# A change to a kernel

A Trainium2 kernel in raw Bass. Each change is traced through the code before it is run; then its result is given, and at the end why.

## The inputs

From the reference program:

~~~python
D_MODEL = 1024
BATCH = 1
SEQ = 256
DEPTH = 2
N_MEM = 256
EPS = 1e-6
DA_HEADS = 8
DA_HEAD_DIM = 64
DA_V_DIM = 2 * DA_HEAD_DIM
DA_WIDTH = DA_HEADS * DA_V_DIM
DA_QK_COLS = DA_HEADS * 2 * DA_HEAD_DIM
DA_LAMBDA_STD = 0.1
Q_BLOCK = 128
SSM_EXPAND = 2
SSM_INNER = SSM_EXPAND * D_MODEL
SSM_HEAD_DIM = 64
SSM_HEADS = SSM_INNER // SSM_HEAD_DIM
SSM_GROUPS = 4
SSM_STATE = 128
SSM_CONV = 5
SSM_CHUNK = 128
SSM_BC_COLS = SSM_GROUPS * SSM_STATE
SSM_CONV_CH = SSM_INNER + 2 * SSM_BC_COLS
SSM_DT_COLS = 2 * SSM_HEADS
DT_MIN = 0.001
DT_MAX = 0.1
XA_HEADS = 4
XA_HEAD_DIM = D_MODEL // XA_HEADS
XA_WIDTH = XA_HEADS * XA_HEAD_DIM
N_BRANCH = 3
GATE_COLS = N_BRANCH * D_MODEL
IN_SIZES = (DA_QK_COLS, DA_QK_COLS, DA_WIDTH, SSM_INNER, SSM_CONV_CH, SSM_DT_COLS, XA_WIDTH, GATE_COLS)
IN_COLS = sum(IN_SIZES)
BRANCH_IN = DA_WIDTH + SSM_INNER + XA_WIDTH
FFN_HIDDEN = -(-8 * D_MODEL // (3 * 256)) * 256
kernel_name = "hybrid_diffattn_bimamba2_memxattn_encoder"
~~~

The reference program's inputs, by name, type and shape:

~~~text
x: float32 [1, 256, 1024]
mem: float32 [1, 256, 1024]
mix_norm_g: float32 [2, 1024]
w_in: float32 [2, 1024, 12352]
da_lambda_q1: float32 [2, 64]
da_lambda_k1: float32 [2, 64]
da_lambda_q2: float32 [2, 64]
da_lambda_k2: float32 [2, 64]
da_subln_g: float32 [2, 128]
ssm_conv_w: float32 [2, 5, 3072]
ssm_conv_b: float32 [2, 3072]
ssm_dt_bias: float32 [2, 2, 32]
ssm_A_log: float32 [2, 2, 32]
ssm_D: float32 [2, 32]
ssm_norm_g: float32 [2, 2048]
mem_norm_g: float32 [2, 1024]
w_mem_kv: float32 [2, 1024, 2048]
w_branch: float32 [2, 4096, 1024]
w_out: float32 [2, 1024, 1024]
ffn_norm_g: float32 [2, 1024]
w_ffn_in: float32 [2, 1024, 5632]
w_ffn_out: float32 [2, 2816, 1024]
final_norm_g: float32 [1024]
~~~

## The kernel

This version passes the check below. Parts that the changes do not touch are left out, as marked.

~~~python
import math
from contextlib import ExitStack
import concourse.bass as bass
from concourse import mybir
F32 = mybir.dt.float32
F32R = mybir.dt.float32r
BF16 = mybir.dt.bfloat16
U32 = mybir.dt.uint32
ACT = mybir.ActivationFunctionType
ALU = mybir.AluOpType
AX = mybir.AxisListType
P = 128
D = 1024
T = 256
NT = T // P
KT = D // P
DEPTH = 2
EPS = 1e-6
HEADS, HALF = 8, 4
DH = 64
XH = 4
SH, SG = 32, 4
HPG = SH // SG
INNER = 2 * D
CONV = 5
FFN = 2816
FT = FFN // P
DA_Q, DA_K, DA_V = 0, D, 2 * D
# ... lines 29 to 33 left out
CONV_T = (INNER + 2 * SG * P) // P
RING = 4
LOOKAHEAD = 3
UT = 2
UC = 512
def lambda_init(layer):
    return 0.8 - 0.6 * math.exp(-0.3 * layer)
def slope(head):
    return 2.0 ** (-(head + 1))
# ... lines 43 to 55 left out
GROUPS = layer_groups()
FIRST_UNIT = [sum(x[2] for x in GROUPS[:i]) for i in range(len(GROUPS))]
UNITS = sum(x[2] for x in GROUPS)
NGROUPS = len(GROUPS)
UNIT_GROUP = [i for i, x in enumerate(GROUPS) for _ in range(x[2])]
assert UNITS % RING == 0 and NGROUPS % 2 == 0
GI = {(x[0], x[1]): i for i, x in enumerate(GROUPS)}
N_FFN = FT // 2
LAST_OUT = FIRST_UNIT[GI["outb", 1]] + 1
CONV_ORDER = (4, 5, 0, 1, 2, 3)
DA_BANK = (3, 3, 3, 3)
XS_BANK = (0, 1, 0, 1, 0, 0, 0, 0)
SSM_BANK = (0, 1, 0, 1, 0, 1, 2, 3)
def layer_plan():
    plan = {engine: {} for engine in ("sp", "pe", "act", "dve", "pool")}
    def put(u, engine, kind, i=0):
        plan[engine].setdefault(u, []).append((kind, i))
    def first(kind, b):
        return FIRST_UNIT[GI[kind, b]]
    late = {("q", 0): 1, ("z", 0): 2, ("k", 1): 1, ("z", 2): 1, ("v", 0): 2, ("xbc", 1): 1, ("z", 3): 2}
    put(6, "dve", "mem_row")
    for g, (kind, b, units, _) in enumerate(GROUPS):
        if kind == "mk":
            put(FIRST_UNIT[g] + units + (2 if b == 0 else 1), "dve", "mk", g)
        if kind in ("mv", "xq", "q", "k", "v", "xbc", "z", "gate0", "gate1", "gate2"):
# ... lines 81 to 141 left out
        if j == HALF - 1:
            put(u + 8, "act", "da_root", half)
            put(u + 9, "dve", "da_norm", half)
            for q in range(2):
                at = u + ((11, 13), (11, 15))[half][q]
                put(at, "pe", "da_out", 2 * half + q)
                put(at + 1, "act", "da_high", 2 * half + q)
                put(at + 1, "dve", "da_low", 2 * half + q)
    x = [69 + 3 * i for i in range(4 * SG)]
    u = first("v", 1)
    put(u + 1, "dve", "cb_prod")
    put(u + 3, "pe", "cb_diag")
    put(u + 4, "dve", "d_gain")
    for g in range(SG):
        u = x[4 * g] + (-8, -5, -5, -6)[g]
        put(u, "pe", "cb", g)
        put(u + 1, "act", "cb_rows", g)
    for k in range(2 * SG):
        u = x[2 * k + 1]
        put(u + 2, "pool", "weigh", k)
        put(u + 5, "pool", "skip", k)
        put(u + 7, "pe", "off", k)
        put(u + 8, "dve", "join", k)
        put(u + 9, "dve", "gated", k)
# ... lines 166 to 222 left out
        put(u + 10 + 2 * b, "act", "mem_high", b)
        put(u + 10 + 2 * b, "dve", "mem_low", b)
    put(first("down", 1) + 9, "dve", "fin_bias")
    return plan
PLAN = layer_plan()
def pool_splits(u):
    u %= UNITS
    mixing = FIRST_UNIT[GI["xbc", 5]] <= u < FIRST_UNIT[GI["gate1", 1]]
    return u % 2 == 1 and u >= 2 * RING and not mixing
SIDE_USES = [29, 26, 30, 22]
PAR_LOADS, ROW_LOADS = 6, 7
FIN_ACT = 384
def build(nc, x, mem, mix_norm_g, w_in, lq1, lk1, lq2, lk2, subln_g, conv_w, conv_b, dt_bias, A_log, D_skip,
          ssm_norm_g, mem_norm_g, w_mem_kv, w_branch, w_out, ffn_norm_g, w_ffn_in, w_ffn_out, final_norm_g, out,
          side_uses):
    ctx = ExitStack()
    with ctx:
        def sb(name, cols, dtype=F32):
            return ctx.enter_context(nc.sbuf_tensor(name, [P, cols], dtype))
        def sem(name):
            return ctx.enter_context(nc.semaphore(name))
        xN_t = sb("xN", NT * D)
        hHL_t = sb("hHL", KT * 2 * T, F32R)
        with nc.sbuf_tensor("actHf", [P, 32 * T], F32) as actHf:
            pass
        actH_t = sb("actH", 32 * T, F32R)
        with nc.sbuf_tensor("actLf", [P, 32 * T], F32) as actLf:
# ... lines 250 to 253 left out
        regA, regB, scr = sb("regA", 6144), sb("regB", 6144), sb("scr", 6400)
# ... lines 255 to 259 left out
        dbias = sb("dbias", NT * T, BF16)
        ident = sb("ident", P)
        tri2 = sb("tri2", 2 * P, F32R)
        upR, loR, onesR = tri2[:, 0:P], tri2[:, P:2 * P], sb("onesR", P, F32R)
        cs_rows = nc.dram_tensor("cs_rows", (NT, 2 * SH, P), F32, kind="Internal").ap()
        mem_rows = nc.dram_tensor("mem_rows", (P, KT, T), F32, kind="Internal").ap()
        small = sb("small", 96)
        gmem = sb("gmem", 8 * DEPTH)
        junk = sb("junk", UC, BF16)
        def v3(ap, n):
            return ap.rearrange("p (a b) -> p a b", a=n)
        xN = v3(xN_t[:, :], NT)
        hHL = hHL_t[:, :].rearrange("p (k s t) -> p k s t", k=KT, s=2)
        hH, hL = hHL[:, :, 0, :], hHL[:, :, 1, :]
        actH, actL = v3(actH_t[:, :], 32), v3(actL_t[:, :], 32)
        raw = raw_t[:, :].rearrange("p (s k c) -> p s k c", s=RING, k=UT)
        wH = wH_t[:, :].rearrange("p (s k c) -> p s k c", s=RING, k=UT)
        wL = wL_t[:, :].rearrange("p (s k c) -> p s k c", s=RING, k=UT)
        DA_A, SSM_A, XA_A, MEM_A, MRG_A = 0, 8, 24, 24, 0
        mkT, mvN, xqT = v3(actHf[:, T * (SSM_A + 8):T * (SSM_A + 16)], KT), v3(regA[:, 2048:4096], NT), v3(regA[:, 4096:6144], KT)
        BT, CT = v3(regA[:, 0:1024], SG), v3(regA[:, 1024:2048], SG)
# ... lines 281 to 294 left out
        attT = v3(scr[:, 2048:2560], NT)
        yN = [v3(actLf[:, T * (SSM_A + 12):T * (SSM_A + 16)], HALF * NT), v3(actLf[:, T * (SSM_A + 8):T * (SSM_A + 12)], HALF * NT)]
        cin = v3(scr[:, 3584:4624], 4)
        xtmp = [v3(actLf[:, T * (SSM_A + 4 * i):T * (SSM_A + 4 * i + 4)], 4) for i in range(2)]
        def conv_tile(n):
            return (BT, CT)[n] if n < 2 else xtmp[n % 2]
        RF = [v3(regA[:, at:at + 512], 4) for at in (2048, 2560, 3072)]
        RB = [v3(regA[:, at:at + 512], 4) for at in range(3584, 5632, 512)]
        cb = [scr[:, 2560:3072], scr[:, 3072:3584]]
        cbprod = v3(regA[:, 4096:5120], SG)
        csT = scr[:, 4624:4752]
        ytmp = scr[:, 0:512]
        xsd = [scr[:, 512:1024], scr[:, 1024:1536]]
        xw = [regA[:, 5632:6144], scr[:, 1536:2048]]
        sg = scr[:, 5120:6144]
        sg1 = [sg, scr[:, 0:1024]]
        hid = scr[:, 0:512]
        gate, gate_corr, up_corr = sg[:, 0:512], sg[:, 512:1024], scr[:, 512:1024]
        gB = scr[:, 1024:2048]
        dtv, aN, cs, eo, wgt = (dts[:, P * i:P * (i + 1)] for i in range(5))
        lnd, dgain = aN, aN[:, 0:NT * SH]
        dt_e, dt_u, dt_x, dt_l, dt_c = (scr[:, P * i:P * (i + 1)] for i in range(5))
        dtT = scr[:, 640:896]
        ones = onesR[:, :].bitcast(F32)
# ... lines 319 to 321 left out
        r_dtb, r_A, r_D = lrow[:, 0:64], lrow[:, 64:128], lrow[:, 128:160]
        eps = small[:, 0:1]
        lam4, nlam2, sub2 = small[:, 2:6], small[:, 6:8], small[:, 8:10]
        ms, mr = small[:, 10:12], small[:, 12:14]
        mx = [small[:, 16 + 4 * i:20 + 4 * i] for i in range(2)]
        nmx = [small[:, 24 + 4 * i:28 + 4 * i] for i in range(2)]
        sm = [small[:, 32 + 4 * i:36 + 4 * i] for i in range(2)]
        rs = [small[:, 40 + 4 * i:44 + 4 * i] for i in range(2)]
        nl = [small[:, 48 + 2 * i:50 + 2 * i] for i in range(2)]
        ss, sr = small[:, 56:64], small[:, 64:72]
        s4, r4 = small[:, 72:76], small[:, 76:80]
        xsum, xr, xss = small[:, 80:82], small[:, 82:84], small[:, 84:88]
        PS = [ctx.enter_context(nc.psum_tensor(f"PS{i}", [P, 1024], F32)) for i in range(2)]
        SS = ctx.enter_context(nc.psum_tensor("S", [P, 2048], F32))
        S = [SS[:, 512 * i:512 * (i + 1)] for i in range(4)]
        par_in, row_in, x_in, stored = (sem(n) for n in ("par_in", "row_in", "x_in", "stored"))
        mem_in = [sem(f"mem_in{part}") for part in range(4)]
        mem_stored = sem("mem_stored")
        gain_in, gain_turned = sem("mem_gain_in"), sem("mem_gain_turned")
        raw_in = [sem(f"raw_in{s}") for s in range(RING)]
        h_done = [sem(f"h_done{s}") for s in range(RING)]
# ... lines 343 to 345 left out
        side_free = [sem(f"side_free{i}") for i in range(4)]
        tri_ready, ident_ready, ones_ready = sem("tri_ready"), sem("ident_ready"), sem("ones_ready")
        par_turned, lam_sum, lam_exp = (sem(n) for n in ("par_turned", "lam_sum", "lam_exp"))
        mem_diag, mem_bcast, mem_turned, mem_h, mem_ready, mem_std = (sem(n) for n in (
            "mem_diag", "mem_bcast", "mem_turned", "mem_h", "mem_ready", "mem_std"))
        x_half = sem("x_half")
        sq_done, sum_done, std_done, hn_done, h_turned, hh_done, h_ready = (sem("norm_" + n) for n in (
            "sq", "sum", "std", "scaled", "turned", "h", "ready"))
        f_turned, f_high, f_ready, f_sq, f_sum, f_std, f_diag, f_row = (sem("ffn_" + n) for n in (
            "turned", "h", "ready", "sq", "sum", "std", "diag", "row"))
        sp_pace, pe_pace = sem("sp_pace"), sem("pe_pace")
        xa_sc, xa_max, xa_exp, xa_p, xa_turned, xa_copied, xa_pv, xa_h, xa_y = (sem("xa_" + n) for n in (
            "sc", "max", "exp", "p", "turned", "copied", "pv", "h", "y"))
        bias_ready = sem("bias_ready")
        da_sc, da_max, da_exp, da_att, da_turned, da_copied, da_pv, da_sd, da_n, da_yt, da_h, da_y = (
            sem("da_" + n) for n in ("sc", "max", "exp", "att", "turned", "copied", "pv", "sd", "n",
                                     "yt", "h", "y"))
        conv_done, silu_done, xs_turned, xs_ready = (sem(n) for n in (
            "conv_done", "silu_done", "xs_turned", "xs_ready"))
        dt_copied, dt_turned, dt_abs, dt_exp, dt_u1, dt_ln, a_ready, cs_done, cs_sub, cs_exp, dt_ready = (sem(n) for n in (
            "dt_copied", "dt_turned", "dt_abs", "dt_exp", "dt_u1", "dt_ln", "a_ready", "cs_done", "cs_sub", "cs_exp", "dt_ready"))
        cb_done, cb_ready, diff_done, exp_done, m_done, diag_done = (sem("ssm_" + n) for n in (
            "cb", "cb_ready", "diff", "exp", "m", "diag"))
        rowf_in = [sem(f"rowf_in{b}") for b in range(len(RF))]
        rowb_in = [sem(f"rowb_in{b}") for b in range(len(RB))]
        cst_turned, cst_copied, cst_stored, log_done = (sem(n) for n in (
            "cst_turned", "cst_copied", "cst_stored", "dt_log"))
        base_ready, fwd_done = sem("dt_base"), sem("ssm_fwd")
        prod_done, cbdiag_done, dgain_done = sem("cb_prod"), sem("cb_diag"), sem("d_gain")
        xw_done, off_done, xsd_done, y_done, sd_done, n_done, yt_done, gh_done, ssm_y = (
            sem("ssm_" + n) for n in ("xw", "off", "xsd", "y", "sd", "n", "yt", "gh", "out"))
        sg_used, br_done = sem("sg_used"), sem("br_done")
        mrg_sum, mrg_turned, mrg_h, mrg_ready = (sem("mrg_" + n) for n in ("sum", "turned", "h", "ready"))
        corr_out, gate_scaled, gate_done, hid_done, hid_h, hid_ready = (sem(n) for n in (
            "corr_out", "gate_scaled", "gate_done", "hid_done", "hid_h", "hid_ready"))
        down_half = sem("down_half")
        fin_in, fin_sq, fin_bias, fin_x, fin_std, fin_rstd, fin_first, fin_second = (sem("fin_" + n) for n in (
            "in", "sq", "bias", "x", "std", "rstd", "first", "second"))
# ... lines 384 to 389 left out
        def cols(view, lay, k, col, n=UC):
            return view[lay, :, k:k + UT, col:col + n]
# ... lines 392 to 408 left out
        def use(lay, u):
            return lay * (UNITS // RING) + u // RING
        def dt_weights(slot):
            return wH[:, slot].rearrange("p k c -> p (k c)")[:, 0:512].rearrange("p (k c) -> p k c", k=4)
        def dt_raw(slot):
            return raw[:, slot].rearrange("p k c -> p (k c)")[:, 0:256].rearrange("p (k c) -> p k c", k=4)
        def halves(ap):
            return ap.rearrange("p (m s t) -> p m s t", m=2, s=2)
        def past_end(lay, u):
            return lay == DEPTH - 1 and u >= UNITS
        def used_after(lay, g):
            return lay * (NGROUPS // 2) + g // 2 + 2
        def wait_full(eng, lay, g):
            u = FIRST_UNIT[g] + GROUPS[g][2] - 1
            eng.wait_ge(unit_used[u % RING], use(lay, u) + 2)
        def wait_evacuated(eng, lay, kind, b):
            g = GI[kind, b]
            eng.wait_ge(psum_free[g % 2], used_after(lay, g))
        def each_step(engine, unit_fn, evac_fn, step_fn):
            u = 0
            while u < UNITS:
                g = UNIT_GROUP[u]
                c = u - FIRST_UNIT[g]
                unit_fn(u, g, c)
                if c == GROUPS[g][2] - 1:
                    evac_fn(g)
                for step in PLAN[engine].get(u, []):
                    step_fn(*step)
                u += 1
        def tick(i):
            return i // 4, i // 2 % 2, i % 2
        def landed(lay, i, bufs):
            return 16 * (len(range(i % len(bufs), 4 * SG, len(bufs))) * lay + i // len(bufs) + 1)
        block = ctx.enter_context(nc.Block())
        @block.sync
        def _(sp):
            def load_mem(part):
                q = slice(256 * part, 256 * (part + 1))
                sp.dma_start(memN[:, :, q], mem[0].rearrange("(t p) c -> p t c", p=P)[:, :, q]).then_inc(mem_in[part], 16)
# ... lines 448 to 477 left out
            def vector_load(j):
                vec = (conv_b, mix_norm_g, ffn_norm_g, ssm_norm_g)[j]
                src = vec.rearrange("l (c q) -> (l c) q", q=P)
                sp.dma_start(prm[vec_at[j]:vec_at[j] + src.shape[0], 2, :], src).then_inc(par_in, 16)
            def small_load(i):
# ... lines 483 to 497 left out
                else:
                    for at, n, v in (((0, 64, dt_bias.rearrange("l a b -> l (a b)")),
                                      (64, 64, A_log.rearrange("l a b -> l (a b)"))) if i == 5 else ((128, SH, D_skip),)):
                        sp.dma_start(rows3[:, :, at:at + n], v.partition_broadcast(P)).then_inc(row_in, 16)
            for lay in range(DEPTH):
                def step(lay, kind, i):
# ... lines 504 to 511 left out
                    elif kind == "mem_keep" and lay == 0:
                        for b in range(4):
                            sp.wait_ge(side_free[b], 2)
                        sp.dma_start(mem_rows, keep).then_inc(mem_stored, 16)
                    elif kind == "rows":
                        g, c, hf = tick(i)
                        if i == 0:
                            sp.wait_ge(cst_stored, 16 * lay + 16)
                            sp.wait_ge(xa_pv, XH * lay + XH)
                        elif i >= len(RF):
                            sp.wait_ge(diff_done, 16 * lay + i - len(RF) + 1)
                        if i == 1:
                            sp.sem_inc(sp_pace, 1)
                            sp.wait_ge(cbdiag_done, lay + 1)
                        elif i >= len(RB):
                            sp.wait_ge(diag_done, 16 * lay + i - len(RB) + 1)
                        sp.sem_inc(sp_pace, 1)
                        q = slice(HPG * g + 4 * hf, HPG * g + 4 * hf + 4)
                        sp.dma_start(RF[i % len(RF)], cs_rows[c, q, :].partition_broadcast(P)
                                     ).then_inc(rowf_in[i % len(RF)], 16)
                        q = slice(SH + HPG * g + 4 * hf, SH + HPG * g + 4 * hf + 4)
                        sp.dma_start(RB[i % len(RB)], cs_rows[c, q, :].partition_broadcast(P)
                                     ).then_inc(rowb_in[i % len(RB)], 16)
                def unit(u, g, c):
                    if lay or u:
                        load(lay, u + LOOKAHEAD)
# ... lines 538 to 545 left out
        def _(pe):
            side = [0, 0, 0, 0]
            def take(lay, bank):
                pe.wait_ge(side_free[bank], lay * side_uses[bank] + side[bank] + 1)
                side[bank] += 1
            def mm(o, l, r, first, last):
                return nc.tensor.matmul(o, l, r, start=first, stop=last, skip_group_check=True)
            def turn(dst, src):
                for k in range(2):
                    for t in range(NT):
                        at = T * k + P * t
                        ins = nc.tensor.transpose(dst[:, at:at + P], src(t, k), ident[:, :])
                return ins
            def mem_turn(b):
                pe.wait_ge(side_free[b], 1)
                pe.wait_ge(mem_in[b], 16)
                turn(S[b], lambda t, k: memN[:, t, P * (2 * b + k):P * (2 * b + k + 1)]).then_inc(mem_turned, 1)
# ... lines 563 to 567 left out
            def keep_busy(n):
                for _ in range(n):
                    mm(PS[1][:, 512:512 + 2 * P], onesR[:, :], tri2[:, :], True, True)
# ... lines 571 to 574 left out
            def operand(kind):
                if kind in ("mk", "mv"):
                    return actH, actL, MEM_A
                if kind.startswith("br"):
                    return actH, actL, {"br0": DA_A, "br1": SSM_A, "br2": XA_A}[kind]
                if kind == "out":
                    return actH, actL, MRG_A
                if kind == "outb":
                    return actH, actL, MRG_A + 4
                if kind == "down":
                    return actH, actL, 0
                return hH, hL, 0
            def wait_operand(lay, kind, b, c):
# ... lines 588 to 595 left out
                elif kind == "br2" and b == 0 and c == 0:
                    pe.wait_ge(xa_y, XH * lay + XH)
                elif kind == "br1" and b == 0 and c % 2 == 0:
                    pe.wait_ge(ssm_y, 8 * lay + c + 2)
# ... lines 600 to 648 left out
                    def rows(t, c):
                        slot = (FIRST_UNIT[g] + c) % RING
                        for kk in range(UT):
                            k = a0 + UT * c + kk
                            a_h, a_l = aH_[:, k, P * t:P * (t + 1)], aL_[:, k, P * t:P * (t + 1)]
                            o = dst[:, UC * t:UC * (t + 1)]
                            mm(o, a_h, wH[:, slot, kk, :], False, False)
                            mm(o, a_l, wH[:, slot, kk, :], False, False)
                            ins = mm(o, a_h, wL[:, slot, kk, :], False, c == units - 1 and kk == UT - 1)
                        return ins
# ... lines 659 to 690 left out
            def step(lay, kind, i):
# ... lines 692 to 735 left out
                elif kind == "xa_turn":
                    take(lay, 2)
                    pe.wait_ge(xa_p, XH * lay + i + 1)
                    for k in range(2):
                        for t in range(NT):
# ... lines 741 to 743 left out
                elif kind == "xa_values":
                    take(lay, 3)
                    pe.wait_ge(xa_copied, XH * lay + i + 1)
                    for e in range(2):
                        for k in range(2):
                            ins = mm(S[3][:, T * e:T * (e + 1)],
                                     mvN[:, k, T * i + P * e:T * i + P * (e + 1)], attT[:, k, :], k == 0, k == 1)
                    ins.then_inc(xa_pv, 1)
                elif kind == "da_scores":
                    half, j = i // HALF, i % HALF
# ... lines 754 to 791 left out
                elif kind == "xs_turn":
                    bank = XS_BANK[i]
                    take(lay, bank)
                    n, t = i // 2 + 2, i % 2
                    pe.wait_ge(silu_done, 6 * lay + n + 1)
                    for j in range(4):
                        ins = nc.tensor.transpose(S[bank][:, P * j:P * (j + 1)], conv_tile(n)[:, j, P * t:P * (t + 1)],
# ... lines 799 to 807 left out
                elif kind == "dt_sums":
# ... lines 809 to 813 left out
                    for tri, q in ((upR, slice(0, SH)), (loR, slice(SH, 2 * SH))):
                        mm(c3[:, :, q], tri[:, :], aHv[:, :, q], True, False)
                        mm(c3[:, :, q], tri[:, :], aLv[:, :, q], False, True)
                    mm(S[0][:, P:2 * P], onesR[:, :], aH_t[:, :], True, False)
                    mm(S[0][:, P:2 * P], onesR[:, :], aL_t[:, :], False, True).then_inc(cs_done, 1)
                elif kind == "cs_turn":
                    take(lay, 1)
                    pe.wait_ge(cs_sub, lay + 1)
                    nc.tensor.transpose(S[1][:, 0:P], cs, ident[:, :]).then_inc(cst_turned, 1)
                elif kind == "cb_diag":
                    take(lay, 3)
                    pe.wait_ge(prod_done, lay + 1)
                    for c in range(NT):
                        for g in range(SG):
                            ins = mm(S[3][:, SG * c + g:SG * c + g + 1], cbprod[:, g, P * c:P * (c + 1)], ones[:, 0:1],
                                     True, True)
                    ins.then_inc(cbdiag_done, 1)
                elif kind == "cb":
                    take(lay, 0)
                    if i == 0:
                        pe.wait_ge(silu_done, 6 * lay + 2)
                    for c in range(NT):
                        ins = mm(S[0][:, T * c:T * (c + 1)], BT[:, i, P * c:P * (c + 1)], CT[:, i, :], True, True)
                    ins.then_inc(cb_done, 1)
                elif kind == "off":
                    take(lay, 3)
                    c = i % 2
                    pe.wait_ge(xw_done, 8 * lay + i + 1)
                    pe.wait_ge(cb_ready, SG * lay + i // 2 + 1)
                    mm(S[3][:, :], cb[i // 2 % 2][:, P * (2 - c):P * (3 - c)], xw[i % 2], True, True).then_inc(off_done, 1)
                elif kind == "diag":
                    g, c, hf = tick(i)
# ... lines 846 to 876 left out
            def split_h(lay, u):
                if past_end(lay, u):
                    return
                slot = u % RING
                n = use(lay, u)
                act.wait_ge(raw_in[slot], 32 * (n + 1))
                act.wait_ge(unit_used[slot], n + 1)
                if GROUPS[UNIT_GROUP[u % UNITS]][0] == "dt":
                    nc.scalar.copy(dt_weights(slot)[:, :, 0:64], dt_raw(slot)).then_inc(h_done[slot], 1)
                else:
                    nc.scalar.copy(wH[:, slot], raw[:, slot]).then_inc(h_done[slot], 1)
# ... lines 888 to 931 left out
            def mem_square(t):
                for part in range(4):
                    act.wait_ge(mem_in[part], 16)
                nc.scalar.activation(mtmp[:, D * t:D * (t + 1)], memN[:, t, :], ACT.Square,
                                     accum_out=ms[:, t:t + 1])
            def mem_root():
                act.drain()
                nc.scalar.activation(mr, ms, ACT.Sqrt, bias=eps, scale=1.0 / D).then_inc(mem_std, 1)
            def mem_high(src, b, gain):
                for k in range(2):
                    ins = nc.scalar.activation(actH[:, MEM_A + 2 * b + k, :], src(k), ACT.Copy,
                                               scale=gain[:, 2 * b + k:2 * b + k + 1])
                ins.then_inc(mem_h, 1)
            def square_half(h):
                for t in range(NT):
                    nc.scalar.activation(squares[2 * h + t], xN[:, t, UC * h:UC * (h + 1)], ACT.Square,
                                         accum_out=xss[:, 2 * h + t:2 * h + t + 1])
                return act.drain()
            def high_turned(b, gain):
                for k in range(2):
                    ins = nc.scalar.activation(hH[:, 2 * b + k, :], S[b][:, T * k:T * (k + 1)], ACT.Copy,
                                               scale=gain[:, 2 * b + k:2 * b + k + 1])
                return ins
# ... lines 955 to 1134 left out
                def unit(u, g, c):
                    split_h(lay, u + LOOKAHEAD)
# ... lines 1137 to 1154 left out
        def _(pool):
# ... lines 1156 to 1158 left out
            nc.gpsimd.affine_select(out=ident[:, :], in_=ident[:, :], compare_op=ALU.not_equal, fill=1.0, base=0,
                                    pattern=[[-1, P]], channel_multiplier=1)
            pool.drain().then_inc(ident_ready, 1)
            tmp = [scr[:, 2560 + P * i:2560 + P * (i + 1)] for i in range(3)]
            for i in range(3):
# ... lines 1164 to 1169 left out
            nc.gpsimd.iota(scr[:, 3072:3584], pattern=[[P, NT], [-1, T]], base=0, channel_multiplier=1,
                           allow_small_or_imprecise_dtypes=True)
            pool.drain().then_inc(tri_ready, 1)
            def split_l(lay, u):
                slot = u % RING
                if not pool_splits(u) or past_end(lay, u):
                    return
                n = use(lay, u)
                pool.wait_ge(h_done[slot], n + 1)
                if GROUPS[UNIT_GROUP[u % UNITS]][0] == "dt":
                    nc.gpsimd.tensor_tensor(dt_weights(slot)[:, :, 64:128], dt_raw(slot),
# ... lines 1181 to 1185 left out
            def step(lay, kind, i):
                g, c = i // 2, i % 2
                if kind == "da_bias":
                    if lay or i:
                        pool.wait_ge(da_max, HEADS * lay + i)
                    nc.gpsimd.tensor_scalar(dbias[:, :], dist[:, :], -8.0 * slope(i), None, ALU.mult).then_inc(bias_ready, 1)
                elif kind == "weigh":
                    pool.wait_ge(xs_ready, 8 * lay + 2 * g + 2)
                    if i == 0:
                        pool.wait_ge(dt_ready, lay + 1)
                    elif i == 1:
                        pool.wait_ge(da_turned, HEADS * lay + HEADS)
                    else:
                        pool.wait_ge(off_done, 8 * lay + i - 1)
                    q = 64 * (1 - c) + SH * (1 - c) + HPG * g
                    nc.gpsimd.tensor_tensor(v3(xw[i % 2], HPG), v3(xsN[g][:, 1 - c, :], HPG),
                                            wgt[:, q:q + HPG].unsqueeze(2).broadcast_to([P, HPG, DH]),
                                            ALU.mult).then_inc(xw_done, 1)
                elif kind == "skip":
                    if i == 0:
                        pool.wait_ge(dgain_done, lay + 1)
                        pool.wait_ge(da_turned, HEADS * lay + HEADS - 1)
                    elif i == 1:
                        pool.wait_ge(da_turned, HEADS * lay + HEADS)
                    else:
                        pool.wait_ge(y_done, 8 * lay + i - 1)
                    nc.gpsimd.tensor_tensor(v3(xsd[i % 2], HPG), v3(xsN[g][:, c, :], HPG),
                                            dgain[:, SH * c + HPG * g:SH * c + HPG * (g + 1)].unsqueeze(2)
                                            .broadcast_to([P, HPG, DH]),
                                            ALU.mult).then_inc(xsd_done, 1)
            for u in range(LOOKAHEAD):
                split_l(0, u)
            for lay in range(DEPTH):
                def group_end(g):
                    kind, b = GROUPS[g][:2]
                    if kind == "br2":
                        pool.wait_ge(br_done, 2 * lay + b + 1)
                        q = mrg[:, :, UC * b:UC * (b + 1)]
                        nc.gpsimd.tensor_tensor(q, q, v3(sg, NT), ALU.add)
                        pool.drain().then_inc(sg_used, 1)
                each_step("pool", lambda u, g, c: split_l(lay, u + LOOKAHEAD), group_end, lambda *s: step(lay, *s))
        @block.vector
        def _(dve):
# ... lines 1229 to 1234 left out
            def split_l(lay, u):
                slot = u % RING
                if pool_splits(u) or past_end(lay, u):
                    return
                n = use(lay, u)
                dve.wait_ge(h_done[slot], n + 1)
                if GROUPS[UNIT_GROUP[u % UNITS]][0] == "dt":
                    v.tensor_tensor(dt_weights(slot)[:, :, 64:128], dt_raw(slot),
                                    dt_weights(slot)[:, :, 0:64].bitcast(F32), ALU.subtract).then_inc(l_done[slot], 1)
                else:
                    v.tensor_tensor(wL[:, slot], raw[:, slot], wH[:, slot].bitcast(F32),
                                    ALU.subtract).then_inc(l_done[slot], 1)
            def low(out_l, full, high, scale=None):
                if scale is None:
                    return v.tensor_tensor(out_l, full, high.bitcast(F32), ALU.subtract)
                return v.scalar_tensor_tensor(out_l, full, scale, high.bitcast(F32), ALU.mult, ALU.subtract)
            def gains(g, n, width):
                return g.unsqueeze(2).broadcast_to([P, n, width])
            def params(lay):
                if lay == 0:
                    dve.wait_ge(par_turned, 1)
                    v.tensor_copy(v3(par[:, 0:256], 2)[:, :, 0:120], v3(S[1][:, 0:256], 2)[:, :, 0:120])
                    v.tensor_copy(par[:, 256:370], S[1][:, 256:370]).then_inc(side_free[1], 1)
                    dve.drain()
                    for i in range(DEPTH):
# ... lines 1260 to 1268 left out
            def mem_factors():
                for t in range(NT):
                    v.tensor_scalar(mdiag[:, t, :], ident[:, :], mr[:, t:t + 1], None, ALU.mult)
                dve.drain().then_inc(mem_diag, 1)
            def mem_split(src, b, g):
                for k in range(2):
                    q = 2 * b + k
                    low(actL[:, MEM_A + q, :], src(k), actH[:, MEM_A + q, :], g[:, q:q + 1])
                dve.drain().then_inc(mem_ready, 1)
# ... lines 1278 to 1327 left out
            def fin_scale(t):
                dve.wait_ge(fin_std, t + 1)
                v.reciprocal(xr[:, t:t + 1], xsum[:, t:t + 1])
                dve.drain().then_inc(fin_rstd, 1)
                q = slice(0, UC) if t == 0 else slice(FIN_ACT, D)
                v.tensor_scalar(fin[:, t, q], fin[:, t, q], xr[:, t:t + 1], None, ALU.mult).then_inc(fin_second, 1)
            def sum_halves(done):
                v.tensor_tensor(xsum, xss[:, 0:2], xss[:, 2:4], ALU.add)
                dve.drain().then_inc(done, 1)
            def low_turned(b, gain, ready):
                for k in range(2):
                    q = 2 * b + k
                    ins = low(hL[:, q, :], S[b][:, T * k:T * (k + 1)], hH[:, q, :], gain[:, q:q + 1])
                ins.then_inc(side_free[b], 1)
                dve.drain().then_inc(ready, 1)
            def step(lay, kind, i):
# ... lines 1344 to 1483 left out
                elif kind == "da_max":
# ... lines 1485 to 1491 left out
                    for m in range(2):
                        for t in range(NT):
                            q = T * (2 * m + t)
                            ins = v.tensor_tensor_reduce(sc[b][:, q:q + T], dbias[:, T * t:T * (t + 1)],
                                                         S[m][:, T * t:T * (t + 1)], 1.0, -3.0e38, ALU.add, ALU.max,
                                                         mx[b][:, 2 * m + t:2 * m + t + 1])
                        ins.then_inc(side_free[m], 1)
                    dve.drain()
                    v.tensor_scalar(nmx[b], mx[b], -0.125, None, ALU.mult).then_inc(da_max, 1)
# ... lines 1501 to 1517 left out
                elif kind == "da_low":
                    dve.wait_ge(da_h, 4 * lay + i + 1)
                    q = slice(DA_A + 2 * i, DA_A + 2 * i + 2)
                    bank = DA_BANK[i]
                    low(actL[:, q, :], v3(S[bank][:, :], 2), actH[:, q, :], p_sub).then_inc(side_free[bank], 1)
                    dve.drain().then_inc(da_y, 1)
                elif kind == "conv":
# ... lines 1525 to 1537 left out
                elif kind == "dt_in":
# ... lines 1539 to 1542 left out
                    dve.drain()
                    v.tensor_tensor(v3(dt_x, NT), turned[:, :, 64:128], v3(dt_x, NT), ALU.add).then_inc(side_free[1], 1)
                    dve.drain()
                    v.scalar_tensor_tensor(dt_e, dt_x, -1.0, dt_x, ALU.mult, ALU.max)
# ... lines 1547 to 1568 left out
                elif kind == "dt_cs":
# ... lines 1570 to 1573 left out
                    dve.drain()
                    v.tensor_tensor(wgt, S[0][:, P:2 * P], cs, ALU.subtract).then_inc(side_free[0], 1)
                    dve.drain().then_inc(cs_sub, 1)
                elif kind == "dt_wgt":
                    dve.wait_ge(cs_exp, lay + 1)
                    v.tensor_tensor(wgt, wgt, dtv, ALU.mult).then_inc(dt_ready, 1)
                elif kind == "cs_base":
                    dve.wait_ge(log_done, lay + 1)
                    dve.wait_ge(cst_turned, lay + 1)
                    v.tensor_tensor(cs, lnd, cs, ALU.subtract)
                    dve.drain().then_inc(base_ready, 1)
                elif kind == "cb_prod":
                    dve.wait_ge(silu_done, 6 * lay + 2)
                    dve.wait_ge(xa_pv, XH * lay + XH)
                    v.tensor_tensor(cbprod, BT, CT, ALU.mult).then_inc(prod_done, 1)
                elif kind == "d_gain":
                    dve.wait_ge(cbdiag_done, lay + 1)
                    for c in range(NT):
                        q = 2 * SH * c + SH
                        ins = v.tensor_tensor(v3(dgain[:, SH * c:SH * (c + 1)], SG), v3(dtv[:, q:q + SH], SG),
                                              gains(S[3][:, SG * c:SG * (c + 1)], SG, HPG), ALU.mult)
                    ins.then_inc(side_free[3], 1)
                    dve.drain()
                    v.tensor_tensor(v3(dgain, NT), v3(dgain, NT), r_D.unsqueeze(1).broadcast_to([P, NT, SH]),
                                    ALU.add).then_inc(dgain_done, 1)
                elif kind == "diff":
                    g, c, hf = tick(i)
                    at = HPG * g + 4 * hf
                    f, b = RF[i % len(RF)], RB[i % len(RB)]
                    q = 2 * SH * c + SH + at
                    dve.wait_ge(fwd_done, 16 * lay + i + 1)
                    dve.wait_ge(rowb_in[i % len(RB)], landed(lay, i, RB))
                    v.tensor_tensor(b, b, gains(cs[:, q:q + 4], 4, P), ALU.add)
                    dve.drain()
                    v.copy_predicated(b, upR[:, :].bitcast(U32).unsqueeze(1).broadcast_to([P, 4, P]), f)
                    dve.drain().then_inc(diff_done, 1)
                elif kind == "decay":
                    g, c, hf = tick(i)
                    if i % 4 == 0:
                        dve.wait_ge(cb_ready, SG * lay + g + 1)
                    dve.wait_ge(exp_done, 16 * lay + i + 1)
                    e = RB[i % len(RB)]
# ... lines 1616 to 1618 left out
                elif kind == "join":
# ... lines 1620 to 1623 left out
                    v.tensor_tensor(v3(ytmp, HPG), v3(S[3][:, :], HPG), gains(eo[:, q:q + HPG], HPG, DH), ALU.mult)
                    dve.drain().then_inc(side_free[3], 1)
                    dve.wait_ge(diag_done, 16 * lay + 2 * i + 2)
                    bank = 1 + i % 2
                    v.tensor_tensor(ytmp, ytmp, S[bank][:, :], ALU.add)
                    dve.drain().then_inc(side_free[bank], 1)
                elif kind == "gated":
                    g, c = i // 2, i % 2
# ... lines 1632 to 1648 left out
                elif kind == "ssm_low":
# ... lines 1650 to 1652 left out
                    for j in range(4):
                        q = 4 * g + j
                        at = slice(P * c, P * (c + 1))
                        ins = low(actL[:, SSM_A + q, at], S[bank][:, P * j:P * (j + 1)], actH[:, SSM_A + q, at],
                                  p_ssm[:, q:q + 1])
                    ins.then_inc(side_free[bank], 1)
                    dve.drain().then_inc(ssm_y, 1)
            dve.wait_ge(gain_turned, 1)
# ... lines 1661 to 1669 left out
            for b in range(4):
                dve.wait_ge(mem_h, b + 1)
                mem_split(lambda k: S[b][:, T * k:T * (k + 1)], b, gmem[:, 0:8])
                if b < 3:
                    split_l(0, b)
                v.tensor_copy(keep[:, 2 * b:2 * b + 2, :], v3(S[b][:, :], 2)).then_inc(side_free[b], 1)
            for lay in range(DEPTH):
                def unit(u, g, c):
                    if u == LAST_OUT:
                        evac(lay, g)
                    split_l(lay, u + LOOKAHEAD)
                def group_end(g):
                    if g != UNIT_GROUP[LAST_OUT]:
                        evac(lay, g)
                each_step("dve", unit, group_end, lambda *s: step(lay, *s))
_INS = ["x", "mem", "mix_norm_g", "w_in", "da_lambda_q1", "da_lambda_k1", "da_lambda_q2", "da_lambda_k2",
        "da_subln_g", "ssm_conv_w", "ssm_conv_b", "ssm_dt_bias", "ssm_A_log", "ssm_D", "ssm_norm_g", "mem_norm_g",
        "w_mem_kv", "w_branch", "w_out", "ffn_norm_g", "w_ffn_in", "w_ffn_out", "final_norm_g"]
def kernel(**inputs):
# ... lines 1689 to 1694 left out
    for name in _INS:
        a = _np.ascontiguousarray(inputs[name])
        arrays[f"in_{name}_dram"] = a
        args.append(nc.dram_tensor(f"in_{name}_dram", a.shape, _mybir.dt.from_np(a.dtype), kind="ExternalInput").ap())
    o = nc.dram_tensor("out_0_dram", (1, T, D), _mybir.dt.float32, kind="ExternalOutput").ap()
# ... lines 1700 to 1703 left out
~~~

## The check

Each version is built for the chip and then run in the instruction-level simulator with its race detector on. The run must end, and the outputs must be finite and agree with the reference within bounds. A version can fail by a data race, a semaphore race, a deadlock, NaN or inf, wrong values, a read of memory that it has not written, or a refusal by the build. The simulator fills memory that was never written with NaN and refuses most reads of bytes that still belong to an earlier tile.

## Change 1, to the kernel above

~~~diff
--- before.py
+++ after.py
@@ -148,11 +148,8 @@
                 put(at + 1, "act", "da_high", 2 * half + q)
                 put(at + 1, "dve", "da_low", 2 * half + q)
     x = [69 + 3 * i for i in range(4 * SG)]
-    u = first("v", 1)
-    put(u + 1, "dve", "cb_prod")
-    put(u + 3, "pe", "cb_diag")
-    put(u + 4, "dve", "d_gain")
     for g in range(SG):
+        put(x[4 * g] + 2, "dve", "d_gain", g)
         u = x[4 * g] + (-8, -5, -5, -6)[g]
         put(u, "pe", "cb", g)
         put(u + 1, "act", "cb_rows", g)
@@ -229,7 +226,7 @@
     u %= UNITS
     mixing = FIRST_UNIT[GI["xbc", 5]] <= u < FIRST_UNIT[GI["gate1", 1]]
     return u % 2 == 1 and u >= 2 * RING and not mixing
-SIDE_USES = [29, 26, 30, 22]
+SIDE_USES = [29, 26, 30, 21]
 PAR_LOADS, ROW_LOADS = 6, 7
 FIN_ACT = 384
 def build(nc, x, mem, mix_norm_g, w_in, lq1, lk1, lq2, lk2, subln_g, conv_w, conv_b, dt_bias, A_log, D_skip,
@@ -266,6 +263,7 @@
         small = sb("small", 96)
         gmem = sb("gmem", 8 * DEPTH)
         junk = sb("junk", UC, BF16)
+        cbeye = sb("cbeye", NT * P, BF16)
         def v3(ap, n):
             return ap.rearrange("p (a b) -> p a b", a=n)
         xN = v3(xN_t[:, :], NT)
@@ -301,7 +299,6 @@
         RF = [v3(regA[:, at:at + 512], 4) for at in (2048, 2560, 3072)]
         RB = [v3(regA[:, at:at + 512], 4) for at in range(3584, 5632, 512)]
         cb = [scr[:, 2560:3072], scr[:, 3072:3584]]
-        cbprod = v3(regA[:, 4096:5120], SG)
         csT = scr[:, 4624:4752]
         ytmp = scr[:, 0:512]
         xsd = [scr[:, 512:1024], scr[:, 1024:1536]]
@@ -330,6 +327,7 @@
         nl = [small[:, 48 + 2 * i:50 + 2 * i] for i in range(2)]
         ss, sr = small[:, 56:64], small[:, 64:72]
         s4, r4 = small[:, 72:76], small[:, 76:80]
+        cbdiag = small[:, 88:90]
         xsum, xr, xss = small[:, 80:82], small[:, 82:84], small[:, 84:88]
         PS = [ctx.enter_context(nc.psum_tensor(f"PS{i}", [P, 1024], F32)) for i in range(2)]
         SS = ctx.enter_context(nc.psum_tensor("S", [P, 2048], F32))
@@ -353,7 +351,7 @@
             "sq", "sum", "std", "scaled", "turned", "h", "ready"))
         f_turned, f_high, f_ready, f_sq, f_sum, f_std, f_diag, f_row = (sem("ffn_" + n) for n in (
             "turned", "h", "ready", "sq", "sum", "std", "diag", "row"))
-        sp_pace, pe_pace = sem("sp_pace"), sem("pe_pace")
+        sp_pace, pe_pace, pool_pace = sem("sp_pace"), sem("pe_pace"), sem("pool_pace")
         xa_sc, xa_max, xa_exp, xa_p, xa_turned, xa_copied, xa_pv, xa_h, xa_y = (sem("xa_" + n) for n in (
             "sc", "max", "exp", "p", "turned", "copied", "pv", "h", "y"))
         bias_ready = sem("bias_ready")
@@ -371,7 +369,7 @@
         cst_turned, cst_copied, cst_stored, log_done = (sem(n) for n in (
             "cst_turned", "cst_copied", "cst_stored", "dt_log"))
         base_ready, fwd_done = sem("dt_base"), sem("ssm_fwd")
-        prod_done, cbdiag_done, dgain_done = sem("cb_prod"), sem("cb_diag"), sem("d_gain")
+        dgain_done = sem("d_gain")
         xw_done, off_done, xsd_done, y_done, sd_done, n_done, yt_done, gh_done, ssm_y = (
             sem("ssm_" + n) for n in ("xw", "off", "xsd", "y", "sd", "n", "yt", "gh", "out"))
         sg_used, br_done = sem("sg_used"), sem("br_done")
@@ -520,10 +518,7 @@
                             sp.wait_ge(xa_pv, XH * lay + XH)
                         elif i >= len(RF):
                             sp.wait_ge(diff_done, 16 * lay + i - len(RF) + 1)
-                        if i == 1:
-                            sp.sem_inc(sp_pace, 1)
-                            sp.wait_ge(cbdiag_done, lay + 1)
-                        elif i >= len(RB):
+                        if i >= len(RB):
                             sp.wait_ge(diag_done, 16 * lay + i - len(RB) + 1)
                         sp.sem_inc(sp_pace, 1)
                         q = slice(HPG * g + 4 * hf, HPG * g + 4 * hf + 4)
@@ -820,14 +815,6 @@
                     take(lay, 1)
                     pe.wait_ge(cs_sub, lay + 1)
                     nc.tensor.transpose(S[1][:, 0:P], cs, ident[:, :]).then_inc(cst_turned, 1)
-                elif kind == "cb_diag":
-                    take(lay, 3)
-                    pe.wait_ge(prod_done, lay + 1)
-                    for c in range(NT):
-                        for g in range(SG):
-                            ins = mm(S[3][:, SG * c + g:SG * c + g + 1], cbprod[:, g, P * c:P * (c + 1)], ones[:, 0:1],
-                                     True, True)
-                    ins.then_inc(cbdiag_done, 1)
                 elif kind == "cb":
                     take(lay, 0)
                     if i == 0:
@@ -1203,12 +1190,14 @@
                                             ALU.mult).then_inc(xw_done, 1)
                 elif kind == "skip":
                     if i == 0:
-                        pool.wait_ge(dgain_done, lay + 1)
                         pool.wait_ge(da_turned, HEADS * lay + HEADS - 1)
                     elif i == 1:
                         pool.wait_ge(da_turned, HEADS * lay + HEADS)
                     else:
                         pool.wait_ge(y_done, 8 * lay + i - 1)
+                    if c == 0:
+                        pool.sem_inc(pool_pace, 1)
+                        pool.wait_ge(dgain_done, SG * lay + g + 1)
                     nc.gpsimd.tensor_tensor(v3(xsd[i % 2], HPG), v3(xsN[g][:, c, :], HPG),
                                             dgain[:, SH * c + HPG * g:SH * c + HPG * (g + 1)].unsqueeze(2)
                                             .broadcast_to([P, HPG, DH]),
@@ -1582,20 +1571,17 @@
                     dve.wait_ge(cst_turned, lay + 1)
                     v.tensor_tensor(cs, lnd, cs, ALU.subtract)
                     dve.drain().then_inc(base_ready, 1)
-                elif kind == "cb_prod":
-                    dve.wait_ge(silu_done, 6 * lay + 2)
-                    dve.wait_ge(xa_pv, XH * lay + XH)
-                    v.tensor_tensor(cbprod, BT, CT, ALU.mult).then_inc(prod_done, 1)
                 elif kind == "d_gain":
-                    dve.wait_ge(cbdiag_done, lay + 1)
+                    dve.wait_ge(cb_ready, SG * lay + i + 1)
                     for c in range(NT):
-                        q = 2 * SH * c + SH
-                        ins = v.tensor_tensor(v3(dgain[:, SH * c:SH * (c + 1)], SG), v3(dtv[:, q:q + SH], SG),
-                                              gains(S[3][:, SG * c:SG * (c + 1)], SG, HPG), ALU.mult)
-                    ins.then_inc(side_free[3], 1)
-                    dve.drain()
-                    v.tensor_tensor(v3(dgain, NT), v3(dgain, NT), r_D.unsqueeze(1).broadcast_to([P, NT, SH]),
-                                    ALU.add).then_inc(dgain_done, 1)
+                        v.tensor_tensor_reduce(cbeye[:, P * c:P * (c + 1)], cb[i % 2][:, (T + P) * c:(T + P) * c + P], ident[:, :], 1.0,
+                                               0.0, ALU.mult, ALU.add, cbdiag[:, c:c + 1])
+                    dve.drain()
+                    for c in range(NT):
+                        q, at = 2 * SH * c + SH + HPG * i, SH * c + HPG * i
+                        ins = v.scalar_tensor_tensor(dgain[:, at:at + HPG], dtv[:, q:q + HPG], cbdiag[:, c:c + 1],
+                                                     r_D[:, HPG * i:HPG * (i + 1)], ALU.mult, ALU.add)
+                    ins.then_inc(dgain_done, 1)
                 elif kind == "diff":
                     g, c, hf = tick(i)
                     at = HPG * g + 4 * hf
~~~

### Trace

1. The hunks in order:
- plan: `cb_prod`, `cb_diag` and the single `d_gain` go; `d_gain` g is put on dve at `x[4 * g] + 2`.
- `SIDE_USES[3]` 22 to 21.
- new SBUF tensor `cbeye`, 256 bf16 columns, 512 bytes per partition.
- view `cbprod` (regA 4096:5120) goes.
- view `cbdiag = small[:, 88:90]` is added.
- semaphore `pool_pace` is added; `prod_done` and `cbdiag_done` go.
- SP `rows`: the i == 1 wait on `cbdiag_done` and its pace increment go.
- PE: the `cb_diag` step goes (bank S[3]).
- Pool `skip`: waits for `dgain_done` per group when c == 0, after a pace increment.
- DVE: `d_gain` now takes the diagonal from `cb` by a masked reduction, then forms 8 columns per chunk.

2. Plan times. `x[4g]` is 69, 81, 93, 105, so `d_gain` stands at 71, 83, 95, 107. `cb` stands at 61, 76, 88, 99, and `cb_rows` one unit later: 62, 77, 89, 100. Each `d_gain` follows its `cb_rows` by 6 to 9 units. `skip` for k = 2g stands at `x[4g+1] + 5` = 77, 89, 101, 113, six units after its `d_gain`. No inversion appears in the plan.

3. Is the slice of `cb` the right diagonal? `mm(S[0][:, T * c:T * (c + 1)], BT[:, i, P * c:P * (c + 1)], CT[:, i, :])` puts rows of chunk c against all 256 positions at columns 256c. The diagonal block is at 256c + 128c = 384c: columns 0:128 and 384:512, which is `(T + P) * c`. `off` reads 256:384 and 128:256, the two cross blocks, which agrees with this layout. Element (p, p) is B_p dot C_p, with p the position, as the removed matmul of `cbprod` against ones gave on its output partitions. The `cb_rows` body is left out; `off` and the printed names treat `cb` as a plain copy of S[0]. On printed lines the values match.

4. Arithmetic. Old: `dtv[64c+32+8g+h] * diag + r_D[8g+h]`. New for i = 0, c = 0: q = 32, at = 0, `r_D[0:8]`. Middle, i = 2, c = 1: q = 64+32+16 = 112, at = 48, `r_D[16:24]`. Last, i = 3, c = 1: q = 120, at = 56, writing 56:64, `r_D[24:32]`. These stay inside dtv's 128, dgain's 64 and r_D's 32. `skip` reads `SH*c + 8g`, the same columns.

5. Operands. `tensor_tensor_reduce` has the argument order of the `da_max` call: out, in0, in1, scale 1.0, initial value 0.0, op0 MULT, op1 ADD, accumulator. Both inputs are fp32 SBUF, starting at partition 0, so the two-quadrant hazard is absent. The bf16 output is only a dump; the accumulator `cbdiag` is fp32, and "VectorE: DVE Perf Modes" in the Trainium skill gives fp32 internal compute. Zeros plus one term sum exactly. `scalar_tensor_tensor` with a [P, 1] fp32 scalar has the form used in `low`.

6. Who writes each operand first? `ident` is written by Pool and already read by DVE in `mem_factors`. `dtv` is already read by DVE in `dt_wgt`. `cb` is covered by `dve.wait_ge(cb_ready, SG * lay + i + 1)`: lay 0 waits 1, 2, 3, 4 and lay 1 waits 5 to 8, the formula of `decay` and `off`. `r_D` was read by DVE before; its storage definition is in left-out lines, so its later lifetime cannot be fully checked.

7. Same-engine hazards. The reductions write `cbdiag`, then `dve.drain()`, then the scalar reads. The skill warns that a [P,1] statistic from a reduction used as the next scalar operand is stale without a fence; the drain stands there. The next `d_gain` rewrites `cbeye` and `cbdiag` about twelve units later in the same in-order queue, with other drained steps between.

8. Does Pool see both chunks? The increment is attached to the c = 1 instruction only. VectorE's queue is strict FIFO by the skill, and the increment fires on completion of the later one. `mem_high` uses the same last-instruction idiom for two writes on the equally FIFO ScalarE. For c = 1, `skip` k = 2g+1 follows k = 2g on Pool, whose wait already passed. Groups 0 to 3 write columns 8g apart, so Pool's reading of group g does not meet DVE's write of g+1.

9. Does `dgain` overwrite `lnd` too early? Both are `aN`. `cs_base` reads `lnd` on DVE and feeds `diff`. The old write came earlier, at `first("v", 1) + 4`; if the old place was after `cs_base`, the new one at 71 and beyond stays after it provided it is no earlier. The unit number is in left-out `layer_groups`. `diff` needs the forward chain built on `cs_base`, which lies before x[0]'s work. No conflict is shown.

10. Can ACT overwrite `cb[g % 2]` for group g+2 while `d_gain` g reads it? `cb_rows` 2 is at 89, `d_gain` 0 at 71. The `cb_rows` waits are left out. `decay` also consumes `cb` up to tick 4g+3, at x[4g+3] = 78 or later, so protection of that last reader also covers a DVE read queued at 71 and drained.

11. SP waits. The i == 1 wait guarded `cbprod` at 4096:5120 against RB[1] (4096:4608) and RB[2] (4608:5120). With `cbprod` gone, the earlier tenant there is `xqT`. Tick 0 waits `xa_pv >= 4*lay + 4`, and the scores that read `xqT` precede those products. Ticks 1 to 3 follow in SP's order. From i = 4, `diag_done` guards reuse. This closes.

12. Bank 3 count. PE loses one `take(lay, 3)` and DVE loses one `side_free[3]` increment per layer. Layer 1 then starts 21 counts above layer 0, consistent with the new constant. The removed `prod_done` wait had no other partner in printed lines. S[0] through S[2] are untouched.

13. Deadlock. DVE at 71 waits on ACT's `cb_rows` at 62, which waits on PE at 61; `decay` already needs that event. Pool waits on DVE work six units before its own. `skip` then feeds the later `y` work. `pool_pace` is incremented only and never awaited in print. No cycle.

14. Space. `cbeye` adds 512 bytes. Left-out allocations include `raw`, `wH`, `wL`, `dts` and others, so the total cannot be formed, though the printed large tensors already fill most of a partition. `small[:, 88:90]` lies within 96 columns and beside no printed view; lines 319 to 321 are left out.

15. Weighing. Nothing printed fails. The riskiest new access is DVE's read of `cb[i % 2]` against ACT's write and rewrite; the write is closed by `dve.wait_ge(cb_ready, SG * lay + i + 1)`, and the rewrite by the later `decay` in the same queue. Residual risks are the tight space and an unseen tenant of `small` or of the `r_D` storage. The forecast is that the version will pass.

Verdict before the run: it passes the check (chance of passing: 84 in 100).

### Result

The version passed the check. It also gave the right result on a Trainium2 chip.

## Why change 1 passed

A near version failed with a data race:

~~~text
RaceCondition: Single-core race (core 0)
WRITE(cbeye) without proper synchronization with prior op WRITE(cbeye) which is DVE instruction #322, but this WRITE is only synchronized with DVE instructions through #321.
Prior Instruction I-14516 : DVE TENSOR_TENSOR_REDUCE wait:S[ssm_cb_ready]>=1 out=[dt.bfloat16@cbeye_set:[[128, 128], [1, 128]], dt.float32@small_set+88:[[96, 128], [1, 1]]] in=[dt.float32@scr_set+2560:[[6400, 128], [1, 128]], dt.float32@ident_set:[[128, 128], [1, 128]], 0, 1] isa_opcode=174 verify=True op_name=TENSOR_TENSOR_REDUCE rd1_en=True subdim=0 shape=CustomDveShape.TTSS imm2=0.0 row=2 perf_max=0 stateful=False 
[cut]
~~~

From that version to this one:

~~~diff
--- before.py
+++ after.py
@@ -264,5 +264,5 @@
         gmem = sb("gmem", 8 * DEPTH)
         junk = sb("junk", UC, BF16)
-        cbeye = sb("cbeye", P, BF16)
+        cbeye = sb("cbeye", NT * P, BF16)
         def v3(ap, n):
             return ap.rearrange("p (a b) -> p a b", a=n)
@@ -1575,6 +1575,6 @@
                     dve.wait_ge(cb_ready, SG * lay + i + 1)
                     for c in range(NT):
-                        v.tensor_tensor_reduce(cbeye[:, :], cb[i % 2][:, (T + P) * c:(T + P) * c + P], ident[:, :], 1.0, 0.0,
-                                               ALU.mult, ALU.add, cbdiag[:, c:c + 1])
+                        v.tensor_tensor_reduce(cbeye[:, P * c:P * (c + 1)], cb[i % 2][:, (T + P) * c:(T + P) * c + P], ident[:, :], 1.0,
+                                               0.0, ALU.mult, ALU.add, cbdiag[:, c:c + 1])
                     dve.drain()
                     for c in range(NT):
~~~

The easiest place to break is the dump output of the masked reduction. `d_gain` issues two `tensor_tensor_reduce` instructions back to back on DVE, with no drain or wait between them. Nobody reads `cbeye`, yet each instruction writes it.

In the passing version the outputs are `cbeye[:, P * c:P * (c + 1)]`: columns 0:128 for c = 0 and 128:256 for c = 1. The tensor is allocated as `NT * P` = 256 columns. The accumulators `cbdiag[:, c:c + 1]` are also distinct, so the pair needs no ordering. The `dve.drain()` that follows stands before the scalar reads of `cbdiag`, and also orders these writes against the next group's.

The near version had `P` columns and wrote `cbeye[:, :]` both times. Its message names a WRITE(cbeye) against the prior WRITE(cbeye) of DVE instruction #322, synchronized only through #321. The prior one reads `scr_set+2560`, which is `cb[0]` at c = 0, so the second is likely the c = 1 reduction.

The deciding rule comes from the message: overlapping writes of two DVE instructions need synchronization, even for a dump. The Trainium skill calls the VectorE queue strict FIFO, so harm on the chip from that dead write is unclear; no chip run of the near version is shown.

The trace in hindsight. The forecast was right, but no step tested the real risk. Step 5 called the bf16 output "only a dump", and step 7 considered `cbeye` only for "The next `d_gain`", about twelve units later (71 to 83). The c = 0 and c = 1 writes inside one step were never compared. Step 15 named the `cb` access as riskiest instead.

Step 14 is false in "beside no printed view": `xss` is `small[:, 84:88]`, directly next to 88:90, though without overlap.

Steps 9, 10 and 14 rested on left-out lines; step 10 also guessed the place of `decay`. The pass settles, for this check, the space, the tenants of `small` and `r_D`, and the reuse of `cb`.

To carry over. When a reduction inside a loop must also write an output that nobody reads, check that back-to-back trips write disjoint columns of it or have a wait or an explicit drain between them, just as for live data.
